# RWKV and stick-breaking attention mixer between two half-weight feed-forward blocks

A Trainium2 kernel in Tile, and a series of changes to it. Each change is traced through the code, then its result is given.

The kernel keeps the 1024 by 512 residual in eight SBUF tiles X and passes it through a feed-forward block, a mixer and a second feed-forward block. Each large float32 product is made by `mm3` from F32R hi and lo halves in three matmuls that accumulate in one PSUM bank. In the mixer a list of dense items (`item_k`, `item_r`, `item_v`, `item_sv`, `item_qk`, `item_p`) is interleaved at build time with the generators `rw_inverse`, `rw_chain` and `att_core`, in the order given by the clocks in `now`. `rw_inverse` sends its 16-wide diagonal blocks through the DRAM tiles da and db, and `rw_chain` carries the state over eight chunks of 64 tokens. Tiles share slots by tag, as NB and NM count them, and a slot passes to the next tile of its tag after the last reader of the earlier one; the framework derives the semaphores from these accesses.

## The inputs

The reference program's inputs, by name, type and shape:

~~~text
x: float32 [1, 512, 1024]
norm_ffn1: float32 [1, 1024]
ffn1_gate: float32 [1, 1024, 2816]
ffn1_up: float32 [1, 1024, 2816]
ffn1_down: float32 [1, 2816, 1024]
norm_mix: float32 [1, 1024]
w_in: float32 [1, 1024, 3328]
sb_q_norm: float32 [1, 64]
sb_k_norm: float32 [1, 64]
sb_out_norm: float32 [1, 512]
rw_mu: float32 [1, 1792]
rw_w0: float32 [1, 512]
rw_w2: float32 [1, 64, 512]
rw_a0: float32 [1, 512]
rw_a2: float32 [1, 64, 512]
rw_g2: float32 [1, 128, 512]
rw_k_k: float32 [1, 512]
rw_k_a: float32 [1, 512]
rw_r_k: float32 [1, 8, 64]
rw_ln_w: float32 [1, 512]
rw_ln_b: float32 [1, 512]
w_out: float32 [1, 1024, 1024]
norm_ffn2: float32 [1, 1024]
ffn2_gate: float32 [1, 1024, 2816]
ffn2_up: float32 [1, 1024, 2816]
ffn2_down: float32 [1, 2816, 1024]
~~~

## The kernel

This version passes the check below.

~~~python
from contextlib import ExitStack
import numpy as np
import concourse.bass as bass
import concourse.tile as tile
from concourse import mybir
F32 = mybir.dt.float32
F32R = mybir.dt.float32r
BF16 = mybir.dt.bfloat16
U32 = mybir.dt.uint32
AF = mybir.ActivationFunctionType
ALU = mybir.AluOpType
MUL, ADD, SUB, MAX, MIN = ALU.mult, ALU.add, ALU.subtract, ALU.max, ALU.min
P = 128
T = 512
D = 1024
DFF = 2816
KD = D // P
NF = DFF // P
CH = 64
NCH = T // CH
SB = 16
NLEV = 2
NBK = 8 * NCH
RMS_EPS = 1e-6
LNX_EPS = 64e-5
KAPPA = float(np.exp(-0.5))
VEC = {}
_off = 0
for _n, _w in (("nf1", 8), ("nmx", 8), ("nf2", 8), ("mu", 14), ("w0", 4), ("a0", 4), ("kk", 4),
               ("ka", 4), ("rk", 4), ("lnw", 4), ("lnb", 4), ("son", 4), ("qn", 1), ("kn", 1)):
    VEC[_n] = _off
    _off += _w
NVEC = _off
CST = {}
_off = 0
for _n, _w in (("ident", 128), ("blk", 128), ("cen", 64), ("i64", 64), ("mA", 128), ("mk", 128), ("d16", 64),
               ("seg", 64)):
    CST[_n] = (_off, _off + _w)
    _off += _w
NCST = _off
def _constants():
    r = np.arange(P)
    r6 = r % CH
    c = np.arange(CH)
    cst = np.zeros((P, NCST), np.float32)
    def put(n, a):
        cst[:, CST[n][0]:CST[n][1]] = a
    put("ident", np.eye(P))
    put("blk", (r[:, None] // CH) == (r[None, :] // CH))
    put("i64", r6[:, None] == c[None, :])
    put("cen", (r6[:, None] == c[None, :]) - 1.0 / CH)
    put("mA", np.concatenate([r6[:, None] < c[None, :], r6[:, None] <= c[None, :]], 1))
    put("mk", r[None, :] >= r[:, None])
    put("d16", (r6[:, None] // SB) == (c[None, :] // SB))
    put("seg", np.broadcast_to(c[None, :] != 0, (P, CH)))
    lev = []
    s = SB
    while s < CH:
        lev.append((r6[:, None] // (2 * s) == c[None, :] // (2 * s))
                   & (r6[:, None] % (2 * s) >= s) & (c[None, :] % (2 * s) < s))
        s *= 2
    return cst, np.concatenate(lev, 1).astype(np.uint32)
def layer(ctx, tc, a, out, dbg=None):
    nc = tc.nc
    pc = ctx.enter_context(tc.tile_pool(name="pc", bufs=1))
    pw = ctx.enter_context(tc.tile_pool(name="pw", bufs=1))
    pb = ctx.enter_context(tc.tile_pool(name="pb", bufs=1))
    pd = ctx.enter_context(tc.tile_pool(name="pd", bufs=1, space=bass.MemoryType.DRAM))
    pp = ctx.enter_context(tc.tile_pool(name="pp", bufs=1, space=bass.MemoryType.PSUM))
    uid = [0]
    def nm(s):
        uid[0] += 1
        return f"{s}_{uid[0]}"
    NB = {"x": 16, "q": 4, "r": 10, "i": 18, "c": 3, "v": 4, "k": 3, "g": 8, "o": 4, "a": 4, "f": 4, "s": 1}
    NM = {"acc": 2, "sd": 1, "mi": 1, "mc": 1, "ma": 3}
    NW = 3
    def slot(tag, s="t", dt=F32, shape=None):
        return pb.tile(shape or [P, T], dt, tag="s" + tag, name=nm(s), bufs=NB[tag])
    def quad(s, dt=F32):
        return pb.tile([P, 2 * T], dt, tag="sq", name=nm(s), bufs=NB["q"])
    def bank(tag, s, shape=None):
        return pp.tile(shape or [P, T], F32, tag=tag, name=nm(s), bufs=NM[tag])
    def small(shape, s="sm", bufs=4):
        return pc.tile(shape, F32, tag=s, name=nm(s), bufs=bufs)
    def c3(ap, f=CH):
        return ap.rearrange("p (c f) -> p c f", f=f)
    X = [pc.tile([P, T], F32, name=f"x{k}") for k in range(KD)]
    vec = pc.tile([P, NVEC], F32, name="vec")
    cst = pc.tile([P, NCST], F32, name="cst")
    lev = pc.tile([P, NLEV * CH], U32, name="lev")
    ones = pc.tile([P, 1], F32, name="ones")
    nc.vector.memset(ones, 1.0 / D)
    nhalf = pc.tile([P, 4], F32, name="nhalf")
    nc.vector.memset(nhalf, -0.5)
    epsr = pc.tile([P, 1], F32, name="epsr")
    nc.vector.memset(epsr, RMS_EPS)
    epsl = pc.tile([P, 1], F32, name="epsl")
    nc.vector.memset(epsl, LNX_EPS)
    sig_insts = []
    pre = [None]
    def act(out_, in_, func, **kw):
        ins = nc.scalar.activation(out_, in_, func, **kw)
        if func in (AF.Exp, AF.Ln):
            follow(ins, pre[0])
        elif func in (AF.Sigmoid, AF.Tanh):
            sig_insts.append(ins)
        return ins
    def follow(ins, before):
        tc.add_manual_dep(ins.ins, before.ins.name,
                          mybir.DependencyInfo(mybir.DependencyClass.NoSync, mybir.DependencyReason.DATA), reason="act")
    def v(n, j=0):
        return vec[:, VEC[n] + j:VEC[n] + j + 1]
    def cs(n):
        return cst[:, CST[n][0]:CST[n][1]]
    def load_split(src, n, s="w"):
        raw = pw.tile([P, T], F32, tag="raw", name=nm(s), bufs=NW)
        nc.sync.dma_start(raw[:, :n], src)
        hi = pw.tile([P, T], F32R, tag="whi", name=nm(s + "h"), bufs=NW)
        lo = pw.tile([P, T], F32R, tag="wlo", name=nm(s + "l"), bufs=NW)
        nc.scalar.copy(hi[:, :n], raw[:, :n])
        nc.gpsimd.tensor_tensor(lo[:, :n], raw[:, :n], hi[:, :n].bitcast(F32), SUB)
        return hi, lo
    def mm3(ps, lh, ll, rh, rl, start, stop):
        nc.tensor.matmul(ps, lhsT=lh, rhs=rh, start=start, stop=False)
        nc.tensor.matmul(ps, lhsT=lh, rhs=rl, start=False, stop=False)
        nc.tensor.matmul(ps, lhsT=ll, rhs=rh, start=False, stop=stop)
    def split(src, tag, scale=None, s="o"):
        if tag == "q":
            t_ = quad(s, F32R)
            hi, lo = t_[:, 0:T], t_[:, T:2 * T]
        else:
            hi = slot(tag, s + "h", F32R)
            lo = slot(tag, s + "l", F32R)
        if scale is None:
            nc.scalar.copy(hi, src)
            nc.vector.tensor_tensor(lo, src, hi.bitcast(F32), SUB)
        else:
            act(hi, src, AF.Copy, scale=scale)
            nc.vector.scalar_tensor_tensor(lo, src, scale, hi.bitcast(F32), MUL, SUB)
        return hi, lo
    def norm_in(g):
        return [split(X[k], "x", v(g, k), "x") for k in range(KD)]
    def norm_scale(want_e=False):
        tot = None
        for k in range(KD):
            sq = slot("r", "sq")
            act(sq, X[k], AF.Square)
            if tot is None:
                tot = sq
            else:
                (nc.gpsimd if k < KD - 1 else nc.vector).tensor_tensor(tot, tot, sq, ADD)
        ps = bank("mc", "ms")
        for j in range(4):
            nc.tensor.matmul(ps[:, j:j + 1], lhsT=tot[:, j * P:(j + 1) * P], rhs=ones, start=True, stop=True)
        ms = small([P, 4], "ms")
        nc.vector.tensor_scalar(ms, ps[:, 0:4], RMS_EPS, None, ADD)
        rs = small([P, 4], "rs")
        nc.gpsimd.tensor_tensor(rs, ms, nhalf, ALU.pow)
        def spread(src, scale):
            pb_ = bank("mc", "sp")
            for j in range(4):
                nc.tensor.matmul(pb_[:, j * P:(j + 1) * P], lhsT=src[:, j:j + 1].to_broadcast([P, P]),
                                 rhs=cs("ident"), start=True, stop=True)
            S_ = slot("f", "S")
            nc.vector.tensor_scalar(S_, pb_, scale, None, MUL)
            return S_
        S = spread(rs, 1.0)
        E = spread(ms, RMS_EPS) if want_e else None
        return S, rs, E
    def gemm(ps, wsrc, xs):
        n = len(xs)
        for k0 in range(0, n, 4):
            kn = min(4, n - k0)
            wh, wl = load_split(wsrc[:, k0 * P:(k0 + kn) * P], kn * P)
            for k in range(k0, k0 + kn):
                ks = slice((k - k0) * P, (k - k0 + 1) * P)
                mm3(ps, wh[:, ks], wl[:, ks], xs[k][0], xs[k][1], k == 0, k == n - 1)
    def dense(wsrc, xs, s):
        ps = bank("acc", s)
        gemm(ps, wsrc, xs)
        return ps
    def ffn(g, wgu, wd, last):
        xs = norm_in(g)
        S = None
        hid = []
        home = ["q"] * NB["q"] + [t_ for t_ in "ivkgr" for _ in range((NB[t_] - 2 * (t_ == "r")) // 2)]
        for f in range(NF):
            pg = dense(wgu[2 * f], xs, "g")
            if S is None:
                S, _, _ = norm_scale()
            pu = dense(wgu[2 * f + 1], xs, "u")
            t = slot("a", "t")
            nc.vector.tensor_tensor(t, pg, S, MUL)
            sg = slot("a", "sg")
            act(sg, t, AF.Silu)
            u = slot("a", "u")
            nc.vector.tensor_tensor(u, pu, S, MUL)
            h = slot("a", "h")
            nc.gpsimd.tensor_tensor(h, sg, u, MUL)
            hid.append(split(h, home[f] if f < len(home) else "a", None, "hd"))
        for m in range(KD):
            ps = dense(wd[m], hid, "dn")
            if last:
                o = slot("a", "out")
                nc.vector.scalar_tensor_tensor(o, ps, 0.5, X[m], MUL, ADD)
                nc.sync.dma_start(out[m], o)
            else:
                nc.vector.scalar_tensor_tensor(X[m], ps, 0.5, X[m], MUL, ADD)
    nc.sync.dma_start(vec, a["vec"])
    for k in range(KD):
        nc.sync.dma_start(X[k], a["xT"][k])
    nc.sync.dma_start(cst, a["cst"])
    nc.sync.dma_start(lev, a["lev"])
    ffn("nf1", a["wgu1"], a["wd1"], False)
    if dbg == "ffn1":
        for k in range(KD):
            nc.sync.dma_start(out[k], X[k])
        return
    w2a2 = slot("g", "w2a2")
    nc.sync.dma_start(w2a2, a["w2a2"])
    g2 = slot("f", "g2")
    nc.sync.dma_start(g2, a["g2"])
    seg = slot("r", "seg")
    nc.gpsimd.tensor_scalar(c3(seg), cs("seg").unsqueeze(1).to_broadcast([P, NCH, CH]), 1.0, None, MUL)
    derived = pc.tile([P, 20], F32, name="derived")
    omu = derived[:, 0:14]
    nc.vector.tensor_scalar(omu, vec[:, VEC["mu"]:VEC["mu"] + 14], -1.0, 1.0, MUL, ADD)
    oka = derived[:, 14:18]
    nc.vector.tensor_scalar(oka, vec[:, VEC["ka"]:VEC["ka"] + 4], -1.0, 1.0, MUL, ADD)
    gq8 = derived[:, 18:19]
    nc.vector.tensor_scalar(gq8, v("qn"), CH ** -0.5, None, MUL)
    ninf = pc.tile([P, P], BF16, name="ninf")
    nc.vector.tensor_scalar(ninf, cs("ident"), -1e30, None, MUL)
    mkb = pc.tile([P, P], BF16, name="mkb")
    nc.vector.tensor_copy(mkb, cs("mk"))
    def eye():
        z = slot("i", "Z")
        nc.gpsimd.tensor_scalar(c3(z), cs("i64").unsqueeze(1).to_broadcast([P, NCH, CH]), 1.0, None, MUL)
        return z
    xs = norm_in("nmx")
    pwa = dense(a["wrw"][12], xs, "wa")
    S, rs, E = norm_scale(True)
    def shifted(ps, mi, tag, s):
        u = slot(tag, s + "u")
        nc.vector.tensor_tensor(u, ps, S, MUL)
        x_ = slot(tag, s)
        act(x_, u, AF.Copy, scale=omu[:, mi:mi + 1])
        nc.vector.scalar_tensor_tensor(x_[:, 1:T], u[:, 0:T - 1], v("mu", mi), x_[:, 1:T], MUL, ADD)
        return x_
    xwa = shifted(pwa, 12, "r", "xwa")
    xg = shifted(dense(a["wrw"][13], xs, "xg"), 13, "r", "xg")
    act(xwa[0:CH], xwa[0:CH], AF.Tanh)
    sgx = slot("f", "sgx")
    act(sgx, xg, AF.Sigmoid)
    Gs, av = [], []
    for j in range(4):
        js = slice(j * P, (j + 1) * P)
        pw_ = bank("mc", "lw")
        nc.tensor.matmul(pw_, lhsT=w2a2[0:CH, js], rhs=xwa[0:CH], start=True, stop=True)
        sw = slot("r", "sw")
        act(sw, pw_, AF.Sigmoid, bias=v("w0", j))
        pa_ = bank("mc", "la")
        nc.tensor.matmul(pa_, lhsT=w2a2[CH:P, js], rhs=xwa[CH:P], start=True, stop=True)
        aj = slot("g", "a")
        act(aj, pa_, AF.Sigmoid, bias=v("a0", j))
        gj = slot("g", "Gs")
        nc.vector.tensor_tensor_scan(gj, seg, sw, 0.0, MUL, ADD)
        Gs.append(gj)
        av.append(aj)
    pre[0] = nc.scalar.preload_act_table_set("natural_log_exp_and_others")
    for ins in sig_insts:
        follow(pre[0], ins)
    rows = (slice(0, CH), slice(CH, P))
    ctxs = {}
    outs = {}
    def item_k(j):
        ps = dense(a["wrw"][4 + j], xs, "k")
        yield
        xk = shifted(ps, 4 + j, "r", "xk")
        sq = slot("r", "ksq")
        act(sq, xk, AF.Square, scale=v("kk", j))
        pn = bank("sd", "kn")
        nc.tensor.matmul(pn, lhsT=cs("blk"), rhs=sq, start=True, stop=True)
        nc.vector.tensor_scalar(sq, pn, 1e-24, None, MAX)
        act(sq, sq, AF.Ln)
        act(sq, sq, AF.Exp, scale=-0.5)
        kn = slot("r", "kkn")
        nc.vector.scalar_tensor_tensor(kn, xk, v("kk", j), sq, MUL, MUL)
        kf = slot("r", "kf")
        nc.vector.tensor_scalar(kf, av[j], v("ka", j), oka[:, j:j + 1], MUL, ADD)
        nc.vector.tensor_tensor(kf, kf, xk, MUL)
        ctxs[j] = dict(kn=kn, kf=kf)
    def item_r(j):
        ps = dense(a["wrw"][j], xs, "r")
        yield
        kn, kf = ctxs[j]["kn"], ctxs[j]["kf"]
        xr = shifted(ps, j, "r", "xr")
        Pd = slot("r", "Pd")
        act(Pd, Gs[j], AF.Exp, scale=-KAPPA)
        PC = small([P, NCH], "PC", 4)
        nc.gpsimd.tensor_scalar(PC.unsqueeze(2), c3(Pd)[:, :, CH - 1:CH], 1.0, None, MUL)
        AR = quad("AR")
        ar = c3(AR, P)
        nc.vector.scalar_tensor_tensor(ar[:, :, 1:CH], c3(kn)[:, :, 1:CH], -1.0, c3(Pd)[:, :, 0:CH - 1], MUL, MUL)
        nc.vector.tensor_scalar(ar[:, :, 0:1], c3(kn)[:, :, 0:1], -1.0, None, MUL)
        nc.vector.tensor_tensor(ar[:, :, CH:P], c3(xr), c3(Pd), MUL)
        nc.vector.scalar_tensor_tensor(xr, xr, v("rk", j), kf, MUL, MUL)
        pbn = bank("sd", "bn")
        nc.tensor.matmul(pbn, lhsT=cs("blk"), rhs=xr, start=True, stop=True)
        bv = ctxs[j]["xv"]
        nc.vector.tensor_tensor(bv, pbn, bv, MUL)
        Pi = slot("r", "Pi")
        act(Pi, Gs[j], AF.Exp, scale=KAPPA)
        BK = quad("BK")
        bk = c3(BK, P)
        nc.vector.tensor_tensor(kn, kn, av[j], MUL)
        for src, q in ((kn, 0), (kf, 1)):
            for p, eng in ((0, nc.vector), (1, nc.gpsimd)):
                o_ = slice(CH * (q ^ p), CH * (q ^ p) + CH)
                eng.tensor_tensor(bk[rows[p], :, o_], c3(src[rows[p]]), c3(Pi[rows[p]]), MUL)
        ctxs[j].update(PC=PC, AR=AR, BK=BK, bv=bv)
    def item_v(j):
        ps = dense(a["wrw"][8 + j], xs, "v")
        yield
        xv = shifted(ps, 8 + j, "r", "xv")
        UV = [slot("r", "UV") for _ in range(2)]
        pt = bank("sd", "tV")
        for c in range(NCH):
            cc = slice(c * CH, (c + 1) * CH)
            for p in range(2):
                nc.tensor.matmul(pt[rows[1 - p], cc], lhsT=xv[rows[p], cc], rhs=cs("cen")[rows[p]],
                                 start=True, stop=True)
        for p in range(2):
            nc.scalar.copy(UV[p][rows[1 - p]], pt[rows[1 - p]])
        ctxs[j].update(UV=UV, xv=xv)
    def rw_inverse(j):
        AR, BK, UV = (ctxs[j][n] for n in ("AR", "BK", "UV"))
        ar, bk = c3(AR, P), c3(BK, P)
        Aa = [slot("i", "Aa") for _ in range(2)]
        Ar = [slot("i", "Ar") for _ in range(2)]
        for h in range(2):
            hs = slice(4 * h, 4 * h + 4)
            for p in range(2):
                pa = bank("mi", "A")
                for c in range(4 * h, 4 * h + 4):
                    cp = slice((c % 4) * P, (c % 4 + 1) * P)
                    nc.tensor.matmul(pa[:, cp], lhsT=bk[rows[p], c], rhs=ar[rows[p], c], start=True, stop=True)
                for dst, o_ in ((Aa, slice(0, CH)), (Ar, slice(CH, P))):
                    nc.vector.tensor_tensor(c3(dst[p])[:, hs], c3(pa, P)[:, :, o_],
                                            cs("mA")[:, o_].unsqueeze(1).to_broadcast([P, 4, CH]), MUL)
        da = pd.tile([CH, 2, NCH, CH], F32, name=nm("da"))
        G = slot("i", "G")
        Lb = G[0:NBK, 0:256]
        for p in range(2):
            nc.sync.dma_start(da[:, p], c3(Aa[p])[rows[p]])
        dq = da.rearrange("s p c t -> s (p c) t")
        for b in range(4):
            sl = slice(SB * b, SB * b + SB)
            nc.sync.dma_start(G[SB * b:SB * b + SB, 0:256].rearrange("q (s t) -> q s t", t=SB),
                              dq[sl, :, sl].rearrange("s q t -> q s t"))
        yield 10
        BKT = []
        for p in range(2):
            pt = bank("mi", "tB")
            for c in range(NCH):
                nc.tensor.transpose(pt[:, c * CH:(c + 1) * CH], bk[rows[p], c], cs("i64")[rows[p]])
            d = slot("i", "BKT")
            nc.scalar.copy(d, pt)
            BKT.append(d)
        pw0 = bank("mi", "W0")
        for c in range(NCH):
            cc = slice(c * CH, (c + 1) * CH)
            for p in range(2):
                o = rows[1 - p]
                nc.tensor.matmul(pw0[rows[p], cc], lhsT=Aa[p][o, cc], rhs=UV[p][o, cc], start=True, stop=True)
        W0 = slot("i", "W0")
        nc.scalar.copy(W0, pw0)
        H = slot("i", "H")
        Xb = c3(H[0:NBK, 0:256], SB)
        nc.gpsimd.memset(H[0:NBK, 0:256], 0.0)
        nc.gpsimd.memset(H[0:NBK, 0:256:SB + 1], 1.0)
        for i in range(1, SB):
            tmp = G[0:NBK, 256:256 + i * i].rearrange("c (k s) -> c k s", s=i)
            nc.vector.tensor_tensor(tmp, Lb[:, i:i + SB * i:SB].unsqueeze(1).to_broadcast([NBK, i, i]),
                                    Xb[:, 0:i, 0:i].rearrange("c s k -> c k s"), MUL)
            nc.vector.tensor_reduce(Xb[:, i:i + 1, 0:i].rearrange("c s k -> c (s k)"), tmp, mybir.AxisListType.X, ADD)
        nc.vector.tensor_copy(c3(H[0:NBK, 256:512], SB), Xb.rearrange("c i k -> c k i"))
        db = pd.tile([NBK, 2, SB, SB], F32, name=nm("db"))
        nc.sync.dma_start(db.rearrange("n f i k -> n (f i k)"), H[0:NBK])
        for b in range(4):
            for p in range(2):
                r0 = CH * p + SB * b
                n0 = (2 * b + p) * NCH
                nc.sync.dma_start(G[r0:r0 + SB, 0:256].rearrange("i (q k) -> i q k", k=SB),
                                  db[n0:n0 + NCH].rearrange("c f i k -> i (c f) k"))
        yield 20
        d16 = cs("d16").rearrange("p (b k) -> p b k", k=SB).unsqueeze(1).to_broadcast([P, NCH, 4, SB])
        X2 = []
        for f in range(2):
            x_ = slot("i", "X")
            nc.gpsimd.tensor_tensor(x_.rearrange("p (c b k) -> p c b k", b=4, k=SB),
                                    G[:, 0:256].rearrange("p (c f k) -> p c f k", f=2, k=SB)[:, :, f:f + 1, :].to_broadcast([P, NCH, 4, SB]),
                                    d16, MUL)
            X2.append(x_)
        Xm, XT = X2
        def prod(l, r):
            ps = bank("mi", "inv")
            for c in range(NCH):
                cc = slice(c * CH, (c + 1) * CH)
                for p in range(2):
                    l_ = l[p] if isinstance(l, list) else l
                    nc.tensor.matmul(ps[rows[p], cc], lhsT=l_[rows[p], cc], rhs=r[rows[p], cc], start=True, stop=True)
            return ps
        for i in range(NLEV):
            ps = prod(Aa, Xm)
            Z = eye()
            nc.vector.copy_predicated(c3(Z), lev[:, i * CH:(i + 1) * CH].unsqueeze(1).to_broadcast([P, NCH, CH]),
                                      c3(ps))
            if i < NLEV - 1:
                psx = prod(XT, Z)
                Xm = slot("i", "X")
                nc.scalar.copy(Xm, psx)
            pst = prod(Z, XT)
            XT = slot("i", "XT")
            nc.scalar.copy(XT, pst)
            yield 6
        ctxs[j].update(Ar=Ar, BKT=BKT, W0=W0, XT=XT)
    def rw_chain(j):
        js = slice(j * P, (j + 1) * P)
        PC, AR, bv, UV, Ar, BKT, W0, XT = (ctxs[j][n] for n in ("PC", "AR", "bv", "UV", "Ar", "BKT", "W0", "XT"))
        St = slot("c", "St")
        for c in range(NCH):
            cc = slice(c * CH, (c + 1) * CH)
            nn = slice((c + 1) * CH, (c + 2) * CH)
            W = W0[:, cc]
            if c:
                pw_ = bank("mc", "W", [P, CH])
                for p in range(2):
                    nc.tensor.matmul(pw_[rows[p]], lhsT=AR[rows[p], c * P:c * P + CH], rhs=St[rows[p], cc],
                                     start=True, stop=True)
                W = small([P, CH], "W", 3)
                nc.vector.tensor_tensor(W, pw_, W0[:, cc], ADD)
            pu = bank("mc", "U", [P, CH])
            for p in range(2):
                nc.tensor.matmul(pu[rows[p]], lhsT=XT[rows[p], cc], rhs=W[rows[p]], start=True, stop=True)
            for p in range(2):
                nc.vector.tensor_copy(UV[p][rows[p], cc], pu[rows[p]])
            if c < NCH - 1:
                pS = bank("mc", "S", [P, CH])
                for p in range(2):
                    nc.tensor.matmul(pS[rows[p]], lhsT=BKT[p][:, cc], rhs=UV[p][:, cc], start=True, stop=True)
                pcs = PC[:, c:c + 1]
                if c:
                    SP = small([P, CH], "SP", 3)
                    nc.vector.tensor_scalar(SP, St[:, cc], pcs, None, MUL)
                    nc.vector.scalar_tensor_tensor(St[:, nn], pS, pcs, SP, MUL, ADD)
                else:
                    nc.vector.tensor_scalar(St[:, nn], pS, pcs, None, MUL)
            yield 3
        py = bank("mc", "y")
        for c in range(NCH):
            cc = slice(c * CH, (c + 1) * CH)
            for p in range(2):
                if c:
                    nc.tensor.matmul(py[rows[p], cc], lhsT=St[rows[p], cc], rhs=AR[rows[p], c * P + CH:(c + 1) * P],
                                     start=True, stop=False)
                nc.tensor.matmul(py[rows[p], cc], lhsT=UV[p][:, cc], rhs=Ar[p][:, cc], start=c == 0, stop=True)
        yc = slot("c", "yc")
        nc.scalar.copy(yc, py)
        yr = slot("c", "yr")
        act(yr, py, AF.Square)
        pv = bank("mc", "var")
        nc.tensor.matmul(pv, lhsT=cs("blk"), rhs=yr, start=True, stop=True)
        act(yr, pv, AF.Ln, scale=1.0 / CH, bias=epsl)
        act(yr, yr, AF.Exp, scale=-0.5)
        nc.vector.scalar_tensor_tensor(yr, yc, v("lnw", j), yr, MUL, MUL)
        nc.vector.scalar_tensor_tensor(yr, yr, v("lnb", j), bv, ADD, ADD)
        pg = bank("mc", "g")
        nc.tensor.matmul(pg, lhsT=g2[:, js], rhs=sgx, start=True, stop=True)
        o = slot("g", "orw")
        nc.vector.tensor_tensor(o, pg, yr, MUL)
        outs[4 + j] = o
        yield 5
    Vt = []
    def item_sv(half):
        ps2 = [bank("acc", "sv") for _ in range(2)]
        for k in range(KD):
            wh, wl = load_split(a["wv"][k], T, "wv")
            for i in range(2):
                ts_ = slice((2 * half + i) * P, (2 * half + i + 1) * P)
                mm3(ps2[i], xs[k][0][:, ts_], xs[k][1][:, ts_], wh, wl, k == 0, k == KD - 1)
        yield
        for i in range(2):
            tt = 2 * half + i
            Vt.append(slot("v", "Vt"))
            act(Vt[tt], ps2[i], AF.Copy, scale=rs[:, tt:tt + 1])
    def item_qk(j, e):
        ps = dense(a["wqk"][4 * e + j], xs, "qk"[e])
        yield
        rn = slot("k", "rn")
        act(rn, ps, AF.Square, scale=CH ** -0.5)
        pm = bank("sd", "qm")
        nc.tensor.matmul(pm, lhsT=cs("blk"), rhs=rn, start=True, stop=True)
        nc.vector.tensor_tensor(rn, pm, E, ADD)
        act(rn, rn, AF.Ln)
        act(rn, rn, AF.Exp, scale=-0.5)
        nc.vector.scalar_tensor_tensor(rn, ps, v("kn") if e else gq8, rn, MUL, MUL)
        ctxs["qk", j, e] = rn
    def att_core(j):
        qh, kh = ctxs["qk", j, 0], ctxs["qk", j, 1]
        po = bank("ma", "o")
        for i in range(4):
            L = (i + 1) * P
            for p in range(2):
                pz = bank("ma", "z")
                nc.tensor.matmul(pz[:, 0:L], lhsT=qh[rows[p], i * P:L], rhs=kh[rows[p], 0:L], start=True, stop=False)
                nc.tensor.matmul(pz[:, i * P:L], lhsT=ninf, rhs=mkb, start=False, stop=True)
                l = slot("a", "l")
                act(l[:, 0:L], pz[:, 0:L], AF.Abs)
                act(l[:, 0:L], l[:, 0:L], AF.Exp, scale=-1.0)
                act(l[:, 0:L], l[:, 0:L], AF.Ln, bias=1.0)
                r = slot("a", "r")
                nc.vector.tensor_scalar(r[:, 0:L], pz[:, 0:L], 0.0, None, MAX)
                nc.vector.tensor_tensor_scan(l[:, 0:L][:, ::-1], r[:, 0:L][:, ::-1], l[:, 0:L][:, ::-1], 0.0, ADD, ADD)
                nc.vector.tensor_tensor(r[:, 0:L], pz[:, 0:L], l[:, 0:L], SUB)
                pt = bank("ma", "wT")
                for b in range(i + 1):
                    nc.tensor.transpose(pt[:, b * P:(b + 1) * P], r[:, b * P:(b + 1) * P], cs("ident"))
                at = slot("a", "at")
                act(at[:, 0:L], pt[:, 0:L], AF.Exp)
                hd = 2 * j + p
                for b in range(i + 1):
                    nc.tensor.matmul(po[rows[p], i * P:L], lhsT=Vt[b][:, hd * CH:(hd + 1) * CH],
                                     rhs=at[:, b * P:(b + 1) * P], start=b == 0, stop=b == i)
                yield 3 + 0.5 * i
        rn = slot("a", "orn")
        act(rn, po, AF.Square, scale=CH ** -0.5)
        pm = bank("ma", "om")
        nc.tensor.matmul(pm, lhsT=cs("blk"), rhs=rn, start=True, stop=True)
        act(rn, pm, AF.Ln, bias=epsr)
        act(rn, rn, AF.Exp, scale=-0.5)
        o = slot("s", "osb")
        nc.vector.scalar_tensor_tensor(o, po, v("son", j), rn, MUL, MUL)
        outs[j] = o
        yield 4
    def item_p(j):
        yield
        if dbg == "mix":
            for k in (j, 4 + j):
                nc.sync.dma_start(out[k], outs[k])
            return
        o2 = [split(outs[4 + j], "o", None, "or"), split(outs[j], "o", None, "os")]
        for q in range(4):
            wh, wl = load_split(a["wo"][4 * j + q], T, "wo")
            for mm in range(2):
                m = 2 * q + mm
                ps = bank("acc", "wo")
                for e in range(2):
                    ks = slice((2 * mm + e) * P, (2 * mm + e + 1) * P)
                    mm3(ps, wh[:, ks], wl[:, ks], o2[e][0], o2[e][1], e == 0, e == 1)
                nc.vector.tensor_tensor(X[m], ps, X[m], ADD)
    STRETCH = 1.5
    HP = {"I": 3000, "C": 3000, "T": 0}
    K, R, V, SV, Q, PR = item_k, item_r, item_v, item_sv, item_qk, item_p
    stream = [
        (K, (0,)), (V, (0,)), (R, (0,)), (SV, (0,)), (SV, (1,)), (Q, (0, 0)), (Q, (0, 1)),
        (K, (1,)), (V, (1,)), (R, (1,)), (Q, (1, 0)), (Q, (1, 1)), (K, (2,)), (V, (2,)),
        (R, (2,)), (PR, (0,)), (Q, (2, 0)), (Q, (2, 1)), (K, (3,)), (V, (3,)),
        (R, (3,)), (PR, (1,)), (Q, (3, 0)), (Q, (3, 1)), (PR, (2,)), (PR, (3,))]
    cost = {K: 6.5, R: 6.5, V: 6, Q: 6.5, PR: 11, SV: 10.5}
    done = {}
    now = {"D": 0.0, "I": 0.0, "C": 0.0, "T": 0.0}
    pend = None
    pos = 0
    side = {"I": [(("I", j), rw_inverse(j), (R, j)) for j in range(4)],
            "C": [(("C", j), rw_chain(j), ("I", j)) for j in range(4)],
            "T": [(("T", j), att_core(j), (Q, j, 1)) for j in range(4)]}
    def dense_step():
        nonlocal pend, pos
        if pos == len(stream):
            it = None
        else:
            f, args = stream[pos]
            it = (f(*args), (f, *args))
            pos += 1
            next(it[0])
            now["D"] += cost[f] * STRETCH
        if pend:
            for _ in pend[0]:
                pass
            done[pend[1]] = now["D"]
        pend = it
    def ready(q):
        return bool(side[q]) and side[q][0][2] in done
    while pos < len(stream) or pend or any(side.values()):
        for q in "ICT":
            if ready(q) and side[q][0][0] not in now:
                now[side[q][0][0]] = 1
                now[q] = max(now[q], done[side[q][0][2]])
        opts = [(now[q], q) for q in "ICT" if ready(q)]
        dn = pos < len(stream) or pend
        if dn:
            need = []
            if pos < len(stream) and stream[pos][0] is PR:
                j = stream[pos][1][0]
                need = [q for q in "CT" if (q, j) not in done]
            if not need:
                opts.append((now["D"], "D"))
        q = min(opts)[1]
        if q == "D":
            dense_step()
        else:
            with tc.high_priority(HP[q]) if HP[q] else ExitStack():
                w = next(side[q][0][1], "end")
            if w == "end":
                done[side[q][0][0]] = now[q]
                side[q].pop(0)
            else:
                now[q] += w
    if dbg == "mix":
        return
    ffn("nf2", a["wgu2"], a["wd2"], True)
def _tiles(w, pad=None):
    k, n = w.shape
    return np.ascontiguousarray(w.reshape(k // P, P, n // P, P).transpose(2, 1, 0, 3).reshape(n // P, P, k))
def host_arrays(inp):
    i = {k: np.asarray(x)[0] for k, x in inp.items()}
    def cols(x):
        return np.asarray(x).reshape(-1, P).T
    def gu(g, u):
        t = np.stack([_tiles(g), _tiles(u)], 1)
        return np.ascontiguousarray(t.reshape(2 * NF, P, D))
    d = {}
    d["xT"] = np.ascontiguousarray(i["x"].T).reshape(KD, P, T)
    d["vec"] = np.ascontiguousarray(np.concatenate(
        [cols(i[n]) for n in ("norm_ffn1", "norm_mix", "norm_ffn2", "rw_mu", "rw_w0", "rw_a0", "rw_k_k", "rw_k_a",
                              "rw_r_k", "rw_ln_w", "rw_ln_b", "sb_out_norm")]
        + [cols(np.concatenate([i[n], i[n]])) for n in ("sb_q_norm", "sb_k_norm")], 1))
    d["cst"], d["lev"] = _constants()
    d["wgu1"] = gu(i["ffn1_gate"], i["ffn1_up"])
    d["wgu2"] = gu(i["ffn2_gate"], i["ffn2_up"])
    d["wd1"] = _tiles(i["ffn1_down"])
    d["wd2"] = _tiles(i["ffn2_down"])
    w = i["w_in"]
    d["wqk"] = _tiles(w[:, 0:1024])
    d["wv"] = np.ascontiguousarray(w[:, 1024:1536]).reshape(KD, P, T)
    d["wrw"] = _tiles(w[:, 1536:])
    w = i["w_out"].reshape(2, 4, P, 4, 2, P)[::-1]
    d["wo"] = np.ascontiguousarray(w.transpose(1, 3, 2, 4, 0, 5)).reshape(16, P, T)
    d["w2a2"] = np.ascontiguousarray(np.concatenate([i["rw_w2"], i["rw_a2"]], 0))
    d["g2"] = np.ascontiguousarray(i["rw_g2"])
    return d
def build(d, dbg=None):
    import concourse.bacc as bacc
    nc = bacc.Bacc("TRN2", target_bir_lowering=False, num_devices=1)
    a = {n: nc.dram_tensor(n, x.shape, mybir.dt.from_np(x.dtype), kind="ExternalInput").ap() for n, x in d.items()}
    out = nc.dram_tensor("out", (KD, P, T), F32, kind="ExternalOutput").ap()
    with tile.TileContext(nc) as tc, ExitStack() as ctx:
        layer(ctx, tc, a, out, dbg)
    return nc
def kernel(**inputs):
    from concourse.bass_utils import run_bass_kernel_spmd
    d = host_arrays(inputs)
    nc = build(d)
    r = run_bass_kernel_spmd(nc, [d], core_ids=[0])
    o = np.asarray(r.results[0]["out"]).reshape(D, T)
    return np.ascontiguousarray(o.T).reshape(1, T, D)
~~~

## The check

Each version is built for the chip and then run in the instruction-level simulator with its race detector on. The run must end, and the outputs must be finite and agree with the reference within bounds. A version can fail by a data race (a PSUM bank conflict among them), a semaphore race, a deadlock, NaN or inf, wrong values, a read of memory that it has not written, or a refusal by the build. The simulator fills memory that was never written with NaN and refuses most reads of bytes that still belong to an earlier tile. Tile gives a tile its slot at its first write; tiles of one tag take their slots in the order in which the code first writes them, while other ready work may be reordered; a deadlock over slots is found when the kernel is built.

## Change 1, to the kernel above

~~~diff
--- before.py
+++ after.py
@@ -71,7 +71,7 @@
     def nm(s):
         uid[0] += 1
         return f"{s}_{uid[0]}"
-    NB = {"x": 16, "q": 4, "r": 10, "i": 18, "c": 3, "v": 4, "k": 3, "g": 8, "o": 4, "a": 4, "f": 4, "s": 1}
+    NB = {"x": 16, "q": 5, "r": 12, "i": 13, "c": 3, "v": 4, "k": 4, "g": 8, "o": 4, "a": 5, "f": 4}
     NM = {"acc": 2, "sd": 1, "mi": 1, "mc": 1, "ma": 3}
     NW = 3
     def slot(tag, s="t", dt=F32, shape=None):
@@ -307,8 +307,8 @@
         nc.vector.scalar_tensor_tensor(xr, xr, v("rk", j), kf, MUL, MUL)
         pbn = bank("sd", "bn")
         nc.tensor.matmul(pbn, lhsT=cs("blk"), rhs=xr, start=True, stop=True)
-        bv = ctxs[j]["xv"]
-        nc.vector.tensor_tensor(bv, pbn, bv, MUL)
+        bv = slot("r", "bv")
+        nc.scalar.copy(bv, pbn)
         Pi = slot("r", "Pi")
         act(Pi, Gs[j], AF.Exp, scale=KAPPA)
         BK = quad("BK")
@@ -322,7 +322,9 @@
     def item_v(j):
         ps = dense(a["wrw"][8 + j], xs, "v")
         yield
+        bv = ctxs[j]["bv"]
         xv = shifted(ps, 8 + j, "r", "xv")
+        nc.vector.tensor_tensor(bv, bv, xv, MUL)
         UV = [slot("r", "UV") for _ in range(2)]
         pt = bank("sd", "tV")
         for c in range(NCH):
@@ -332,7 +334,7 @@
                                  start=True, stop=True)
         for p in range(2):
             nc.scalar.copy(UV[p][rows[1 - p]], pt[rows[1 - p]])
-        ctxs[j].update(UV=UV, xv=xv)
+        ctxs[j]["UV"] = UV
     def rw_inverse(j):
         AR, BK, UV = (ctxs[j][n] for n in ("AR", "BK", "UV"))
         ar, bk = c3(AR, P), c3(BK, P)
@@ -348,16 +350,17 @@
                 for dst, o_ in ((Aa, slice(0, CH)), (Ar, slice(CH, P))):
                     nc.vector.tensor_tensor(c3(dst[p])[:, hs], c3(pa, P)[:, :, o_],
                                             cs("mA")[:, o_].unsqueeze(1).to_broadcast([P, 4, CH]), MUL)
-        da = pd.tile([CH, 2, NCH, CH], F32, name=nm("da"))
+        da = pd.tile([2, CH, NCH, CH], F32, name=nm("da"))
         G = slot("i", "G")
         Lb = G[0:NBK, 0:256]
         for p in range(2):
-            nc.sync.dma_start(da[:, p], c3(Aa[p])[rows[p]])
-        dq = da.rearrange("s p c t -> s (p c) t")
-        for b in range(4):
-            sl = slice(SB * b, SB * b + SB)
-            nc.sync.dma_start(G[SB * b:SB * b + SB, 0:256].rearrange("q (s t) -> q s t", t=SB),
-                              dq[sl, :, sl].rearrange("s q t -> q s t"))
+            nc.sync.dma_start(da[p], c3(Aa[p])[rows[p]])
+        for p in range(2):
+            for b in range(4):
+                sl = slice(SB * b, SB * b + SB)
+                r0 = (4 * p + b) * NCH
+                nc.sync.dma_start(G[r0:r0 + NCH, 0:256].rearrange("c (s t) -> c s t", t=SB),
+                                  da[p, sl, :, sl].rearrange("s c t -> c s t"))
         yield 10
         BKT = []
         for p in range(2):
@@ -387,19 +390,17 @@
         nc.vector.tensor_copy(c3(H[0:NBK, 256:512], SB), Xb.rearrange("c i k -> c k i"))
         db = pd.tile([NBK, 2, SB, SB], F32, name=nm("db"))
         nc.sync.dma_start(db.rearrange("n f i k -> n (f i k)"), H[0:NBK])
-        for b in range(4):
-            for p in range(2):
-                r0 = CH * p + SB * b
-                n0 = (2 * b + p) * NCH
-                nc.sync.dma_start(G[r0:r0 + SB, 0:256].rearrange("i (q k) -> i q k", k=SB),
-                                  db[n0:n0 + NCH].rearrange("c f i k -> i (c f) k"))
+        for q in range(8):
+            for f in range(2):
+                nc.sync.dma_start(G[SB * q:SB * q + SB, f * P:(f + 1) * P].rearrange("i (c k) -> i c k", k=SB),
+                                  db[NCH * q:NCH * q + NCH, f].rearrange("c i k -> i c k"))
         yield 20
         d16 = cs("d16").rearrange("p (b k) -> p b k", k=SB).unsqueeze(1).to_broadcast([P, NCH, 4, SB])
         X2 = []
         for f in range(2):
             x_ = slot("i", "X")
             nc.gpsimd.tensor_tensor(x_.rearrange("p (c b k) -> p c b k", b=4, k=SB),
-                                    G[:, 0:256].rearrange("p (c f k) -> p c f k", f=2, k=SB)[:, :, f:f + 1, :].to_broadcast([P, NCH, 4, SB]),
+                                    c3(G[:, f * P:(f + 1) * P], SB).unsqueeze(2).to_broadcast([P, NCH, 4, SB]),
                                     d16, MUL)
             X2.append(x_)
         Xm, XT = X2
@@ -539,7 +540,7 @@
         nc.tensor.matmul(pm, lhsT=cs("blk"), rhs=rn, start=True, stop=True)
         act(rn, pm, AF.Ln, bias=epsr)
         act(rn, rn, AF.Exp, scale=-0.5)
-        o = slot("s", "osb")
+        o = slot("g", "osb")
         nc.vector.scalar_tensor_tensor(o, po, v("son", j), rn, MUL, MUL)
         outs[j] = o
         yield 4
@@ -560,19 +561,18 @@
                     mm3(ps, wh[:, ks], wl[:, ks], o2[e][0], o2[e][1], e == 0, e == 1)
                 nc.vector.tensor_tensor(X[m], ps, X[m], ADD)
     STRETCH = 1.5
-    HP = {"I": 3000, "C": 3000, "T": 0}
     K, R, V, SV, Q, PR = item_k, item_r, item_v, item_sv, item_qk, item_p
     stream = [
-        (K, (0,)), (V, (0,)), (R, (0,)), (SV, (0,)), (SV, (1,)), (Q, (0, 0)), (Q, (0, 1)),
-        (K, (1,)), (V, (1,)), (R, (1,)), (Q, (1, 0)), (Q, (1, 1)), (K, (2,)), (V, (2,)),
-        (R, (2,)), (PR, (0,)), (Q, (2, 0)), (Q, (2, 1)), (K, (3,)), (V, (3,)),
-        (R, (3,)), (PR, (1,)), (Q, (3, 0)), (Q, (3, 1)), (PR, (2,)), (PR, (3,))]
+        (K, (0,)), (R, (0,)), (V, (0,)), (SV, (0,)), (SV, (1,)), (Q, (0, 0)), (Q, (0, 1)),
+        (K, (1,)), (R, (1,)), (V, (1,)), (Q, (1, 0)), (Q, (1, 1)), (K, (2,)), (R, (2,)),
+        (V, (2,)), (PR, (0,)), (Q, (2, 0)), (Q, (2, 1)), (K, (3,)), (R, (3,)),
+        (V, (3,)), (PR, (1,)), (Q, (3, 0)), (Q, (3, 1)), (PR, (2,)), (PR, (3,))]
     cost = {K: 6.5, R: 6.5, V: 6, Q: 6.5, PR: 11, SV: 10.5}
     done = {}
     now = {"D": 0.0, "I": 0.0, "C": 0.0, "T": 0.0}
     pend = None
     pos = 0
-    side = {"I": [(("I", j), rw_inverse(j), (R, j)) for j in range(4)],
+    side = {"I": [(("I", j), rw_inverse(j), (V, j)) for j in range(4)],
             "C": [(("C", j), rw_chain(j), ("I", j)) for j in range(4)],
             "T": [(("T", j), att_core(j), (Q, j, 1)) for j in range(4)]}
     def dense_step():
@@ -610,8 +610,7 @@
         if q == "D":
             dense_step()
         else:
-            with tc.high_priority(HP[q]) if HP[q] else ExitStack():
-                w = next(side[q][0][1], "end")
+            w = next(side[q][0][1], "end")
             if w == "end":
                 done[side[q][0][0]] = now[q]
                 side[q].pop(0)
~~~

The stream order becomes item_k, item_r, item_v, with bv in its own r slot and multiplied by xv in item_v, while NB, the da and db layouts, the tag of osb and the scheduling priorities also change. Two things are to be checked: whether the r and i slots cover every tile live at once, and whether the rows of G, da and db name the same blocks throughout.

In tag r an open `rw_chain` holds bv and two UV. Beyond that `item_k` and `item_v` peak at three live tiles and `item_r` at four: kn, kf, and xr with Pd or bv with Pi. `(PR, (0,))` waits for chain 0 and precedes `(K, (3,))`, so at most two older chains are open: 6 + 4 = 10 of 12 slots. In tag i, `now` starts inverse 2 at 172.5, five chunks into chain 1: the chain's Ar, Ar, BKT, BKT, W0, XT and the new Aa, Aa, Ar, Ar, G are 11. The step at 182.5 follows the eighth chunk: two old Ar and nine new tiles, again 11. The other inverses need at most ten, so 13 suffice. In tag g `item_r(j)` reads the a and Gs tiles of j for the last time before orw and osb of j are written, so the eight slots also take osb.

Row (4p + b) * 8 + c of G holds block b of chunk c from `da[p]`; H and db keep that row. The reload sends db rows 8q + c, q = 4p + b, to partitions 16q + i = 64p + 16b + i, columns 128f + 16c + k. The X tiles read c and k there, and d16 keeps block b, so the names agree.

Verdict: it passes the check.

Result: the version passed the check.

## Change 2, to the kernel above

~~~diff
--- before.py
+++ after.py
@@ -307,8 +307,8 @@
         nc.vector.scalar_tensor_tensor(xr, xr, v("rk", j), kf, MUL, MUL)
         pbn = bank("sd", "bn")
         nc.tensor.matmul(pbn, lhsT=cs("blk"), rhs=xr, start=True, stop=True)
-        bv = ctxs[j]["xv"]
-        nc.vector.tensor_tensor(bv, pbn, bv, MUL)
+        bv = slot("r", "bv")
+        nc.scalar.copy(bv, pbn)
         Pi = slot("r", "Pi")
         act(Pi, Gs[j], AF.Exp, scale=KAPPA)
         BK = quad("BK")
~~~

In item_r, bv becomes a new tile of tag r filled by a scalar copy of pbn, in place of the product of pbn and xv written over xv. Two things are to be checked: whether the bv that rw_chain adds to yr holds the value it needs, and whether the ten r slots always yield one for the added tile.

The matmul into pbn has `lhsT=cs("blk")`, which is one inside each head's 64 rows, and `rhs=xr` after xr was multiplied by `v("rk", j)` and kf. Each of the 64 rows of a head in pbn therefore carries one and the same number per token, the head's sum of the products of r, rk and k. The bonus term is that sum times the value row xv. Here the write of bv is `nc.scalar.copy(bv, pbn)`, and `ctxs[j].update(PC=PC, AR=AR, BK=BK, bv=bv)` hands it to `rw_chain`, whose lnb line adds it to yr. The factor xv is gone for all four j.

Tag r: xv is now last read by the 16 matmuls into pt, in `item_v`, ahead of `item_r`. There kn, kf, UV, UV and xr with Pd, or bv with Pi, are six. Chain 0 ends at clock 115.25, before item_r 2 at 156, and chain 1 at 188.75, before item_r 3 at 220.5, so one older chain adds three: nine of ten slots. The slots hold; orw is finite and wrong.

Verdict: it gives wrong values.

Result: the version gave wrong values.

~~~text
output 0 (1, 512, 1024): relative error 1.599e-01 (under 2e-2 is asked for); farthest at (0, 5, 397): -10.209887504577637 for -3.808309555053711
~~~

## Change 3, on top of change 1

~~~diff
--- before.py
+++ after.py
@@ -71,7 +71,7 @@
     def nm(s):
         uid[0] += 1
         return f"{s}_{uid[0]}"
-    NB = {"x": 16, "q": 5, "r": 12, "i": 13, "c": 3, "v": 4, "k": 4, "g": 8, "o": 4, "a": 5, "f": 4}
+    NB = {"x": 16, "q": 5, "r": 13, "i": 13, "c": 2, "v": 4, "k": 4, "g": 8, "o": 4, "a": 5, "f": 4}
     NM = {"acc": 2, "sd": 1, "mi": 1, "mc": 1, "ma": 3}
     NW = 3
     def slot(tag, s="t", dt=F32, shape=None):
@@ -474,7 +474,7 @@
         nc.tensor.matmul(pv, lhsT=cs("blk"), rhs=yr, start=True, stop=True)
         act(yr, pv, AF.Ln, scale=1.0 / CH, bias=epsl)
         act(yr, yr, AF.Exp, scale=-0.5)
-        nc.vector.scalar_tensor_tensor(yr, yc, v("lnw", j), yr, MUL, MUL)
+        nc.vector.scalar_tensor_tensor(yr, py, v("lnw", j), yr, MUL, MUL)
         nc.vector.scalar_tensor_tensor(yr, yr, v("lnb", j), bv, ADD, ADD)
         pg = bank("mc", "g")
         nc.tensor.matmul(pg, lhsT=g2[:, js], rhs=sgx, start=True, stop=True)
~~~

Tag r gains a slot, tag c drops to two, and the lnw product in rw_chain reads py from PSUM where it read the copy yc. Two things are to be checked: whether St, yc and yr can share two c slots, and whether py can be held in tag mc until that read while pv is written in the same tag.

St is last read by the matmuls into py, `lhsT=St[rows[p], cc]`. Both yc and yr are first written from py, after those matmuls, so St is dead by then and yc with yr fill two c slots. The chains run one after another, so an older yr has been read into its orw before the next St is written. Two c slots serve.

Tag mc has one bank, `"mc": 1`. py takes it, and yc and `act(yr, py, AF.Square)` read it. The next tile of the tag is pv, first written by the `cs("blk")` matmul on yr, and that write needs the bank free. The last reader of py is now the lnw line, `scalar_tensor_tensor(yr, py, ...)`.

That line also reads yr as the Exp left it. The Exp reads the Ln, and the Ln reads pv. So pv waits for py's bank, py's bank waits for the lnw product, and the lnw product waits for pv: one slot, two tiles that must be live together. The circle closes in the first chain, j = 0, and the build cannot finish.

Verdict: it deadlocks.

Result: the version deadlocked.

~~~text
DeadlockException: Deadlock detected!
Tile var_953_4300 (needed by I-4301, InstMatmult from kernel.py::474) is waiting for a slot of tag 'mc' of pool 'pp' (bufs=1); all of that tag's slots are held by y_950_4265.
Tile woh_1145_5182 (needed by I-5184, InstTensorCopy from kernel.py::120) is waiting for a slot of tag 'whi' of pool 'pw' (bufs=3); all of that tag's slots are held by woh_1130_5116, woh_1135_5138, woh_1140_5160.
Tile w_1196_5472 (needed by I-5473, InstDMACopy from kernel.py::117) is waiting for a slot of tag 'raw' of pool 'pw' (bufs=3); all of that tag's slots are held by w_1173_5289, w_1176_5307, wo_1144_5180.
[cut]
~~~

## Change 4, on top of change 1

~~~diff
--- before.py
+++ after.py
@@ -183,7 +183,7 @@
         xs = norm_in(g)
         S = None
         hid = []
-        home = ["q"] * NB["q"] + [t_ for t_ in "ivkgr" for _ in range((NB[t_] - 2 * (t_ == "r")) // 2)]
+        home = [t_ for t_, n_ in (("q", 5), ("i", 7), ("r", 6), ("k", 2), ("v", 2)) for _ in range(n_)]
         for f in range(NF):
             pg = dense(wgu[2 * f], xs, "g")
             if S is None:
~~~

The home list in ffn, formerly computed from NB, becomes a fixed list of tags and counts for the hi and lo pairs of hid. Two things are to be checked: whether the r slots hold their six pairs alongside the other r tiles of ffn, and whether the i slots hold their seven pairs until the down projection reads them.

The list gives q to f 0 to 4, i to f 5 to 11, r to f 12 to 17, k to 18 and 19, v to 20 and 21. Six r pairs are 12 tiles and NB["r"] is 12. The other r tiles of `ffn` are the eight sq of `norm_scale`, written at f = 0; the first, which stays live as tot, is read out by four matmuls well before f = 12. The r slots hold.

Tag i has 13 slots, and seven pairs are 14 tiles. Pairs 5 to 10 take 12 and the hi of f = 11 takes the thirteenth by `nc.scalar.copy(hi, src)`. The lo of f = 11 then waits for an i slot.

All 13 holders are in hid, and every `dense(wd[m], hid, "dn")` reads them, so each is held until m = 7 has read it. Tag acc has two banks, room for m = 0 and m = 1 at most. Either group includes k = 11, whose `rhs=rl` is the missing lo, so neither can end, neither frees a bank, and m = 2 to 7 never start. The lo waits for slots that only matmuls behind it can free.

Verdict: it deadlocks.

Result: the version deadlocked.

~~~text
DeadlockException: Deadlock detected!
Tile hdl_264_1194 (needed by I-1196, InstTensorTensor from kernel.py::136) is waiting for a slot of tag 'si' of pool 'pb' (bufs=13); all of that tag's slots are held by hdh_143_677, hdh_163_763, hdh_183_849, hdh_203_935, hdh_223_1021, hdh_243_1107, hdh_263_1193, hdl_144_678, hdl_164_764, hdl_184_850, hdl_204_936, hdl_224_1022, hdl_244_1108.
Tile seg_619_2893 (needed by I-2894, InstTensorScalarPtr from kernel.py::224) is waiting for a slot of tag 'sr' of pool 'pb' (bufs=12); all of that tag's slots are held by hdh_283_1279, hdh_303_1365, hdh_323_1451, hdh_343_1537, hdh_363_1623, hdh_383_1709, hdl_284_1280, hdl_304_1366, hdl_324_1452, hdl_344_1538, hdl_364_1624, hdl_384_1710.
[cut]
~~~

## Change 5, on top of change 1

~~~diff
--- before.py
+++ after.py
@@ -71,7 +71,7 @@
     def nm(s):
         uid[0] += 1
         return f"{s}_{uid[0]}"
-    NB = {"x": 16, "q": 5, "r": 12, "i": 13, "c": 3, "v": 4, "k": 4, "g": 8, "o": 4, "a": 5, "f": 4}
+    NB = {"x": 16, "q": 4, "r": 10, "i": 18, "c": 3, "v": 4, "k": 3, "g": 8, "o": 4, "a": 4, "f": 4, "s": 1}
     NM = {"acc": 2, "sd": 1, "mi": 1, "mc": 1, "ma": 3}
     NW = 3
     def slot(tag, s="t", dt=F32, shape=None):
~~~

The slot counts in NB return to those of the first kernel, with q, r, k and a smaller, i larger and an s entry, under the newer item order. Two things are to be checked: whether ten r slots can serve bv, xv, UV and the temporaries of item_k and item_r, and whether four q slots can serve AR and BK across successive j.

Counting in code order, an open `rw_chain` holds three r tiles: bv and two UV. `item_k` adds at most three (xk, sq, kn, then xk, kn, kf). `item_r` adds four: kn and kf with u and xr, then with xr and Pd. When bv is written, Pd has had its last read in the ar lines and xr in the pbn matmul, so bv and Pi bring it back to four. `item_v` adds three: bv, u, xv, then bv, UV, UV. `(PR, (0,))` waits for chain 0 and stands before `(K, (3,))`, so at most two older chains are open, and 6 + 4 fits ten.

In tag q, AR lives to the end of its chain, BK to the transposes in the second step of its inverse. Inverse 0 ends at clock 86.25, before item_r 1 at 99: AR 0, AR 1, BK 1. Chain 0 ends at 115.25 and inverse 1 passes its transposes at 127.75, before item_r 2 at 147: AR 1, AR 2, BK 2. Chain 1 ends at 188.75 and inverse 2 passes them at 182.5, before item_r 3 at 211.5. Three of four slots are used. Tags k and a have the counts and the users of the first kernel, which passes.

Verdict: it passes the check.

Result: the version passed the check.

## Change 6, on top of change 1

~~~diff
--- before.py
+++ after.py
@@ -71,7 +71,7 @@
     def nm(s):
         uid[0] += 1
         return f"{s}_{uid[0]}"
-    NB = {"x": 16, "q": 5, "r": 12, "i": 13, "c": 3, "v": 4, "k": 4, "g": 8, "o": 4, "a": 5, "f": 4}
+    NB = {"x": 16, "q": 5, "r": 13, "i": 13, "c": 2, "v": 4, "k": 4, "g": 8, "o": 4, "a": 5, "f": 4}
     NM = {"acc": 2, "sd": 1, "mi": 1, "mc": 1, "ma": 3}
     NW = 3
     def slot(tag, s="t", dt=F32, shape=None):
~~~

Tag r goes from twelve slots to thirteen and tag c from three to two, with no other line altered. Two things are to be checked: whether St has had its last read by the time yr needs a slot beside yc, and whether the home list derived from NB still places every pair of hid within the slots of its tag.

St is read by the W matmuls of each chunk after the first and last by `nc.tensor.matmul(py[rows[p], cc], lhsT=St[rows[p], cc], ...)`. yc is copied from py and yr is first written by `act(yr, py, AF.Square)`, so both follow those matmuls. In code order St alone is live until py is complete, then yc and yr: two tiles. The generators of `side["C"]` run one after another, and each reads its yr into orw in its last step, so the next St finds yc and yr dead. Two slots serve each chain.

home is computed from NB and does not name c. For r, (13 - 2) // 2 is 5, so the list is 5 q, 6 i, 2 v, 2 k, 4 g and 5 r, 24 entries for NF = 22. The pairs take 5 of 5 q tiles, 12 of 13 i slots, 4 of 4 v, 4 of 4 k, 8 of 8 g, and for f 19 to 21 six of 13 r. The eight sq of `norm_scale` come at f = 0 and are read out before those r pairs. Every pair has its slots until the down projection has read it.

Verdict: it passes the check.

Result: the version passed the check.

## Change 7, to the kernel above

~~~diff
--- before.py
+++ after.py
@@ -539,7 +539,7 @@
         nc.tensor.matmul(pm, lhsT=cs("blk"), rhs=rn, start=True, stop=True)
         act(rn, pm, AF.Ln, bias=epsr)
         act(rn, rn, AF.Exp, scale=-0.5)
-        o = slot("s", "osb")
+        o = slot("g", "osb")
         nc.vector.scalar_tensor_tensor(o, po, v("son", j), rn, MUL, MUL)
         outs[j] = o
         yield 4
~~~

The tile osb that att_core writes moves from its own one-slot tag s to tag g, which also holds the av, Gs and orw tiles. Two things are to be checked: whether a g slot is released in time for each osb and orw, and whether each osb keeps its slot until item_p splits it.

Tag g has eight slots. After the loop over j that fills Gs and av, w2a2 has had its last read and the slots hold four a and four Gs tiles. `item_r(j)` is the last reader of both `av[j]` and `Gs[j]`. orw of index j comes at the end of `rw_chain(j)`, which needs `rw_inverse(j)`, which needs `(R, j)` in done. osb of index j comes at the end of `att_core(j)`, which needs `(Q, j, 1)`, and the stream lists that item after `(R, (j,))`.

Let J be the highest j whose `item_r` is finished. Then 8 - 2(J + 1) a and Gs tiles are live, and at most 2(J + 1) orw and osb tiles exist. The sum never passes eight, even before `item_p` frees any, so each new tile finds a slot.

osb is stored in `outs[j]` and read by `split(outs[j], "o", None, "os")` in `item_p(j)`, a scalar copy and a vector subtract. A slot passes on after its last reader, so osb stands until both are done. The g pairs of the second `ffn` are written after every `item_p` in code order and wait for those reads.

Verdict: it passes the check.

Result: the version passed the check.
